# A change to a kernel

A Trainium2 kernel in raw Bass. Each change is traced through the code before it is run; then its result is given, and at the end why.

## The inputs

From the reference program:

~~~python
D_MODEL = 1024
BATCH = 1
SEQ = 512
DEPTH = 2
CHUNK = 64
N_META = 16
N_MIXERS = 2
D_FF = 4 * D_MODEL
EPS = 1e-6
M_HEADS = 8
M_DQK = D_MODEL // (2 * M_HEADS)
M_DV = D_MODEL // M_HEADS
M_QK = M_HEADS * M_DQK
M_V = M_HEADS * M_DV
M_IN = 2 * M_QK + 2 * M_V + 2 * M_HEADS
M_CHUNK = 64
A_HEADS = 8
A_DH = D_MODEL // (2 * A_HEADS)
A_DV = 2 * A_DH
Q_BLOCK = 128
SUBLN_EPS = 1e-5
N_MLSTM = (DEPTH + 1) // 2
N_DIFF = DEPTH // 2
kernel_name = "hybrid_mlstm_diffattn_stream_encoder"
_drawn_inputs = setup_inputs
def setup_inputs(seed: int = 0) -> dict:
    key = jax.random.key(seed)
    ks = jax.random.split(key, 16)
    nrm = jax.random.normal
    f32 = jnp.float32
    x = nrm(ks[0], (BATCH, SEQ, D_MODEL), f32)
    meta_tokens = nrm(ks[1], (N_META, D_MODEL), f32)
    norm_gains = 1.0 + 0.02 * nrm(ks[2], (DEPTH, 2, D_MODEL), f32)
    mlstm_w_in = nrm(ks[3], (N_MLSTM, D_MODEL, M_IN), f32) * D_MODEL ** -0.5
    ig_bias = 0.1 * nrm(ks[4], (N_MLSTM, M_HEADS), f32)
    fg_bias = jnp.linspace(3.0, 6.0, M_HEADS, dtype=f32)[None, :] + 0.1 * nrm(ks[5], (N_MLSTM, M_HEADS), f32)
    mlstm_b_gate = jnp.concatenate([ig_bias, fg_bias], axis=-1)
    mlstm_head_gain = 1.0 + 0.02 * nrm(ks[6], (N_MLSTM, M_V), f32)
    mlstm_w_out = nrm(ks[7], (N_MLSTM, M_V, D_MODEL), f32) * M_V ** -0.5
    diff_w_in = nrm(ks[8], (N_DIFF, D_MODEL, 3 * D_MODEL), f32) * D_MODEL ** -0.5
    diff_lambda = 0.1 * nrm(ks[9], (N_DIFF, 4, A_DH), f32)
    diff_head_gain = 1.0 + 0.02 * nrm(ks[10], (N_DIFF, A_HEADS * A_DV), f32)
    diff_w_out = nrm(ks[11], (N_DIFF, A_HEADS * A_DV, D_MODEL), f32) * (A_HEADS * A_DV) ** -0.5
    mlp_w_up = nrm(ks[12], (DEPTH, D_MODEL, D_FF), f32) * D_MODEL ** -0.5
    mlp_w_down = nrm(ks[13], (DEPTH, D_FF, D_MODEL), f32) * D_FF ** -0.5
    final_gain = 1.0 + 0.02 * nrm(ks[14], (D_MODEL,), f32)
    return {"x": x, "meta_tokens": meta_tokens, "norm_gains": norm_gains,
            "mlstm_w_in": mlstm_w_in, "mlstm_b_gate": mlstm_b_gate,
            "mlstm_head_gain": mlstm_head_gain, "mlstm_w_out": mlstm_w_out,
            "diff_w_in": diff_w_in, "diff_lambda": diff_lambda,
            "diff_head_gain": diff_head_gain, "diff_w_out": diff_w_out,
            "mlp_w_up": mlp_w_up, "mlp_w_down": mlp_w_down, "final_gain": final_gain}
def setup_inputs(seed=0):
    import zlib
    import numpy as np
    out = dict(_drawn_inputs(seed))
    spreads = {}
    factors = {'mlstm_head_gain': 5.08, 'diff_lambda': 8.0, 'diff_head_gain': 7.245, 'final_gain': 2.853}
    for name, (base, spread) in spreads.items():
        noise = np.random.default_rng([zlib.crc32(name.encode()), seed]).standard_normal(out[name].shape)
        drawn = base * np.exp(spread * noise) if base else spread * noise
        out[name] = __import__('jax').numpy.asarray(drawn.astype(out[name].dtype))
    for name, factor in factors.items():
        out[name] = (out[name] * factor).astype(out[name].dtype)
    return out
~~~

## The kernel

This version passes the check below. Parts that the changes do not touch are left out, as marked.

~~~python
from contextlib import ExitStack
import math
import concourse.bass as bass
from concourse import mybir
ALU = mybir.AluOpType
ACT = mybir.ActivationFunctionType
AX = mybir.AxisListType
F32 = mybir.dt.float32
F32R = mybir.dt.float32r
BF16 = mybir.dt.bfloat16
ds = bass.ds
P = 128
D = 1024
NMETA = 16
X = 512
T = NMETA + X
HALF = T // 2
CB = D // P
FF = 4096
GROUPS = FF // D
HEADS = 8
DQK = 64
GATE_COL = 3072
FG_ROW = 32
EPS = 1e-6
SUBLN_EPS = 1e-5
LAMBDA_INIT = 0.8 - 0.6 * math.exp(-0.3)
NEG = -1e30
SCORE_SCALE = DQK ** -0.5
NM_MAX = 28.0
RING = 4
RAW = 2
AHEAD = 2
MISSED = [(7, 6), (14, 12)]
CAME = [(0, 0, 0), (9, 9, 8)]
U_IN0, U_OUT0, U_MLP0 = 0, 24, 32
U_IN1, U_OUT1, U_MLP1 = 96, 120, 128
U_END = 192
ALL = [(0, HALF), (HALF, HALF)]
SEQ = [(NMETA, X)]
B_SUM = 6
B_S0, B_ND = 2, 6
QSPLIT = 256
PIECES = [(0, 0, 256, B_S0, 0), (1, 128, 256, B_S0, 256),
# ... lines 45 to 47 left out
DCOL = [sum(q[2] - q[1] for q in PIECES[:n]) for n in range(len(PIECES) + 1)]
DW = DCOL[-1]
D_FULL = DCOL[-2]
P_BANKS = [(B_S0, 384, 0), (B_S0 + 1, 416, 384), (B_S0 + 2, 272, 800), (B_S0 + 3, 272, 1072)]
P_CUTS = [(0, 800), (800, D_FULL), (D_FULL, DW)]
DIAG = [(DCOL[0], 128), (DCOL[1], 128), (DCOL[5], 128), (DCOL[3], 128), (DCOL[6], 16)]
B_SC, B_TR1, B_PV1 = (2, 4), 6, 7
LAST_BANKS = [0, 1, 2, 3, 0, 1, 0, 1]
OUT_BANKS = [(4, 5), (6, 7), (2, 3), (1, 0)]
# ... lines 57 to 59 left out
def wait(eng, sem, value):
    if not isinstance(value, int) or value > 0:
        eng.wait_ge(sem, value)
def heads_loop(eng, lead, step, tail=1):
    pairs = (HEADS - 1 - lead) // 2
    for h in range(-lead, 1):
        step(h, h % 2, h // 2)
    with eng.Fori(0, pairs) as i:
        step(i * 2 + 1, 1, i)
        step(i * 2 + 2, 0, i + 1)
    for h in range(2 * pairs + 1, HEADS + tail):
        step(h, h % 2, h // 2)
def exists(h):
    return not isinstance(h, int) or 0 <= h < HEADS
def program(nc, a, out):
    with ExitStack() as ctx:
        cursor = [(nc.sbuf_base + 63) // 64 * 64]
        limit = nc.sbuf_usable_end
        def place(name, shape, dt, where, end):
            size = 2 if dt == BF16 else 4
            for n in shape[1:]:
                size *= n
            size = (size + 31) // 32 * 32
            assert where[0] + size <= end, (name, where[0] + size - end)
            t = nc.alloc_sbuf_tensor_at(name, shape, dt, offset=where[0])
            where[0] += size
            return t
        def new(name, shape, dt=F32):
            return place(name, shape, dt, cursor, limit)
# ... lines 89 to 156 left out
        vth1 = [place(f"vth1{par}", [P, 4, P], F32R, w0, limit) for par in range(2)]
        vtl1 = [place(f"vtl1{par}", [P, 4, P], F32R, w0, limit) for par in range(2)]
        vmeta = [place(f"vmeta{par}", [96, P], F32R, w0, limit) for par in range(2)]
# ... lines 160 to 162 left out
        att_meta = place("att_meta", [96, X], F32R, w0, limit)
# ... lines 164 to 174 left out
        ps = ctx.enter_context(nc.psum_tensor("ps", [P, 8, 512], F32))
        gate_rows = nc.dram_tensor("gate_rows", [2 * HEADS, T], F32).ap()
        def sem(name):
            return ctx.enter_context(nc.semaphore(name))
        def sems(names):
            return [sem(n) for n in names.split()]
        raw_in = [sem(f"raw_in{i}") for i in range(RAW)]
        mrow_in = [sem(f"mrow_in{i}") for i in range(2)]
        nrow_in = [sem(f"nrow_in{i}") for i in range(2)]
        small_in, gains_in, more_in, meta_come, lamv_in, m_sent, nm_sent, out_sent = sems("small_in gains_in more_in meta_come lamv_in m_sent nm_sent out_sent")
        ones_made, consts, ident_made, gain_t, gain_rd, gw_zero, gwh_done, gw_ready = sems(
            "ones_made consts ident_made gain_t gain_rd gw_zero gwh_done gw_ready")
        x_t, hx_rd, meta_t0, hm_rd = sems("x_t hx_rd meta_t0 hm_rd")
        split_hi, split_lo, unit_done, evac = sems("split_hi split_lo unit_done evac")
        h_ready, yh_done, y_ready, sq_done, acc_done, sum_done, ln_done, rb_ready = sems(
            "h_ready yh_done y_ready sq_done acc_done sum_done ln_done rb_ready")
        relu_done, sqa_done, ah_done, a_ready = sems("relu_done sqa_done ah_done a_ready")
        gate_mm, gate_dve, gate_act, u_t, ucol_rd = sems("gate_mm gate_dve gate_act u_t ucol_rd")
        sq_hi, sq_lo, sq_hi1, sq_lo1 = sems("sq_hi sq_lo sq_hi1 sq_lo1")
        p_done, ph_done, vh_done, vl_done = sems("p_done ph_done vh_done vl_done")
        stack_hi, stack_lo, v_t, dpre, dexp, dready, emn_done = sems(
            "stack_hi stack_lo v_t dpre dexp dready emn_done")
        s_done, p_ready, pv_done, den_done, num_rd, den_sq, x_rd, ssq_done, t_rd = sems(
            "s_done p_ready pv_done den_done num_rd den_sq x_rd ssq_done t_rd")
        lsig, w_done, hln_done, e_done, rs_rd, z_mul, zh_rd, z_ready = sems(
            "lsig w_done hln_done e_done rs_rd z_mul zh_rd z_ready")
        x_in = [sem(f"x_in{i}") for i in range(4)]
        unit_in = [sem(f"unit_in{i}") for i in range(3)]
        half_in = sem("half_in")
        qhi_done, qlo_done, khi_done, klo_done, v_t1, vt_rd1, meta_t, meta_rd = sems(
            "qhi_done qlo_done khi_done klo_done v_t1 vt_rd1 meta_t meta_rd")
        pv_done1, pv_rd1, ssq_done1, hln_done1, rs_rd1, z_mul1, zh_rd1 = sems(
            "pv_done1 pv_rd1 ssq_done1 hln_done1 rs_rd1 z_mul1 zh_rd1")
        sc_done = [sem(f"sc_done{c}") for c in range(2)]
        max_done = [sem(f"max_done{c}") for c in range(2)]
        exp_done = [sem(f"exp_done{c}") for c in range(2)]
        rden_rd, e1_rd, attn_rd, at_t, at_rd, atl_rd = sems("rden_rd e1_rd attn_rd at_t at_rd atl_rd")
        mask_base, mask_half, mask_made, qm_done, vtl_rd1, metal_rd = sems(
            "mask_base mask_half mask_made qm_done vtl_rd1 metal_rd")
        lam_dve, lam_act = sems("lam_dve lam_act")
        hg_done, fsum, fln, frs, fmul_act, fmul_dve = sems("hg_done fsum fln frs fmul_act fmul_dve")
        out_t = [sem(f"out_t{i}") for i in range(2)]
        w_in0, w_in1 = a["mlstm_w_in"][0], a["diff_w_in"][0]
        w_out0, w_out1 = a["mlstm_w_out"][0], a["diff_w_out"][0]
        def columns(w, c0, n):
            return w.rearrange("(k p) m -> p k m", p=P)[:, :, ds(c0, n)]
        def halves(t):
            return t.rearrange("p (s n) -> p s n", s=2)
        def banks(u, spans):
            b = 2 * (u % 2)
            return ps[:, b:b + 2, 0:HALF] if len(spans) == 2 else ps[:, u % 4, 0:X]
        def tokens(t, spans):
            return halves(t) if len(spans) == 2 else t[:, NMETA:T]
# ... lines 228 to 230 left out
            def load_x(j):
                sp.dma_start(xin[:, :, 256 * j:256 * j + 256],
                             a["x"][0].rearrange("(i p) d -> p i d", p=P)[:, :, 256 * j:256 * j + 256]).then_inc(x_in[j], 16)
# ... lines 234 to 239 left out
            def load(slot, src, split=None):
                if split is not None:
                    sp.wait_ge(split_lo, split)
                sp.dma_start(raw[:, slot, :, :], src).then_inc(raw_in[slot], 16)
            def load_unit(slot, src, split):
                sp.wait_ge(split_lo, split)
                sp.dma_start(raw[:, slot // 2, :, P * (slot % 2):P * (slot % 2) + P], src).then_inc(unit_in[slot], 16)
            def load_halves(w, c0, c1):
                sp.dma_start(raw[:, 0, :, 0:DQK], columns(w, c0, DQK)).then_inc(unit_in[0], 16)
                sp.dma_start(raw[:, 0, :, DQK:P], columns(w, c1, DQK)).then_inc(half_in, 16)
            def head0(h, split):
                for j in range(3):
                    if split is not None:
                        sp.wait_ge(split_lo, split + j)
                    elif j > 0:
                        load_x(j + 1)
                    if j == 0:
                        load_halves(w_in0, h * DQK, h * DQK + D // 2)
                    else:
                        sp.dma_start(raw[:, j // 2, :, P * (j % 2):P * (j % 2) + P],
                                     columns(w_in0, h * P + D * j, P)).then_inc(unit_in[j], 16)
            def out_weights(w, base):
                if base == U_OUT0:
                    sp.wait_ge(split_lo, base - 2)
                    load_halves(w, 0, DQK)
                else:
                    load_unit(0, columns(w, 0, P), base - 2)
                load_unit(1, columns(w, P, P), base - 1)
                load(1, columns(w, 256, 256), base)
                for j in range(2):
                    load(j, columns(w, 512 + 256 * j, 256), base + 4 + 2 * j - 2)
            def mlp(layer, base):
                up = a["mlp_w_up"][layer]
                down = a["mlp_w_down"][layer].rearrange("(g k p) m -> g p k m", k=CB, p=P)
                with sp.Fori(0, GROUPS) as g:
                    for j in range(4):
                        load(j % 2, columns(up, g * D + 256 * j, 256), g * 16 + (base + 2 * j - 2))
                    for j in range(4):
                        src = down[ds(g, 1), :, :, 256 * j:256 * j + 256].rearrange("g p k m -> p (g k) m")
                        load(j % 2, src, g * 16 + (base + 8 + 2 * j - 2))
# ... lines 280 to 295 left out
        def _(pool):
# ... lines 297 to 319 left out
            def m_row(n, p):
                pool.dma_start(mbc[p][:, :], gate_rows[ds(n, 1), :].broadcast_to([P, T])).then_inc(mrow_in[p], 16)
            def nm_row(n, p):
                pool.dma_start(nmbc[p][:, :], gate_rows[ds(n + HEADS, 1), :].broadcast_to([P, T])).then_inc(nrow_in[p], 16)
# ... lines 324 to 342 left out
            nc.gpsimd.memset(qmask[0:64, :], NEG)
            nc.gpsimd.memset(kmask[0:64, :], 1.0).then_inc(mask_base, 1)
            for par in range(2):
                nc.gpsimd.memset(vmeta[par][:, :].bitcast(F32), 0.0).then_inc(mask_made, 1)
            pool.wait_ge(mask_base, 1)
            nc.gpsimd.affine_select(out=qmask[0:64, :], in_=qmask[0:64, :], compare_op=ALU.is_ge, fill=0.0, base=0,
                                    pattern=[[1, X]], channel_multiplier=-P)
            nc.gpsimd.affine_select(out=kmask[0:64, :], in_=kmask[0:64, :], compare_op=ALU.is_ge, fill=0.0,
                                    base=-NMETA - 64, pattern=[[1, T]], channel_multiplier=-P).then_inc(mask_base, 1)
            pool.wait_ge(mask_base, 2)
            nc.gpsimd.affine_select(out=qmask[0:64, :], in_=qmask[0:64, :], compare_op=ALU.is_ge, fill=0.0, base=63,
                                    pattern=[[-1, X]], channel_multiplier=P)
            nc.gpsimd.affine_select(out=kmask[0:64, :], in_=kmask[0:64, :], compare_op=ALU.is_ge, fill=0.0,
                                    base=NMETA + P - 1, pattern=[[-1, T]], channel_multiplier=P).then_inc(mask_base, 1)
            pool.wait_ge(mask_half, 1)
            for par in (1, 0):
                if par == 0:
                    pool.wait_ge(unit_done, U_IN1)
                for c in range(2):
                    b1 = 64 - 64 * c
                    nc.gpsimd.tensor_copy(qm[par][c][b1:b1 + 64, :], qmask[b1:b1 + 64, :]).then_inc(mask_made, 1)
                    nc.gpsimd.tensor_copy(khm[par][c][b1:b1 + 64, :], kmask[b1:b1 + 64, :]).then_inc(mask_made, 1)
            pool.wait_ge(mask_made, 10)
            nc.gpsimd.memset(att_meta[:, :].bitcast(F32), 0.0).then_inc(mask_made, 1)
            with pool.Fori(0, HEADS) as i:
                pool.wait_ge(sq_hi1, i + 1)
# ... lines 369 to 371 left out
        def _(act):
            def copy(o, i, scale=1.0):
                return nc.scalar.activation(o, i, ACT.Copy, scale=scale)
            def split(u, k, layer):
                if isinstance(u, int) and u >= U_END:
                    return
                if k % 2 == 0:
                    missed = 16 * MISSED[layer][k // 2]
                    act.wait_ge(raw_in[k // 2], (u - k) * 4 + (16 - missed))
                wait(act, unit_done, u - RING + 1)
                copy(wh[:, k, :, :], raw[:, k // 2, :, P * (k % 2):P * (k % 2) + P]).then_inc(split_hi, 1)
            def split_unit(u, j, layer, head):
                act.wait_ge(unit_in[j], head * 16 + (CAME[layer][j] + 1) * 16)
                if layer == 0 and j == 0:
                    act.wait_ge(half_in, head * 16 + 16)
                wait(act, unit_done, u - 2)
                copy(wh[:, j, :, :], raw[:, j // 2, :, P * (j % 2):P * (j % 2) + P]).then_inc(split_hi, 1)
            def norm_prep(n, b, spans):
                t0 = spans[0][0]
                copy(yh[:, b, t0:T], h[:, b, t0:T], gains[:, 8 * n + b:8 * n + b + 1]).then_inc(yh_done, 1)
                wait(act, acc_done, 8 * n + b if n > 0 else b - 1)
                sq = tbuf if n == 0 and b % 2 else abuf
                nc.scalar.activation(sq[:, t0:T], h[:, b, t0:T], ACT.Square).then_inc(sq_done, 1)
            def norm_factor(n, spans, bank=B_SUM):
                act.wait_ge(sum_done, n + 1)
                src = ps[:, bank:bank + 2, 0:HALF] if len(spans) == 2 else ps[:, bank, 0:X]
                nc.scalar.activation(tokens(rb[:, :], spans), src, ACT.Ln, bias=eps_d[:, 0:1], scale=1.0 / D).then_inc(ln_done, 1)
                act.wait_ge(ln_done, n + 1)
                nc.scalar.activation(tokens(rb[:, :], spans), tokens(rb[:, :], spans), ACT.Exp, scale=-0.5).then_inc(rb_ready, 1)
# ... lines 401 to 424 left out
            def decays(n1, par):
                act.wait_ge(dpre, n1 + 1)
                d = dmat
                nc.scalar.activation(d[:, 0:D_FULL], d[:, 0:D_FULL], ACT.Exp, scale=-1.0)
                nc.scalar.activation(d[0:16, D_FULL:DW], d[0:16, D_FULL:DW], ACT.Exp, scale=-1.0).then_inc(dexp, 1)
            def row(par, pair):
                act.wait_ge(nrow_in[1 - par], pair * 16 + 16 * (par + 1))
                nc.scalar.activation(nmbc[1 - par][:, :], nmbc[1 - par][:, :], ACT.Exp, scale=2.0).then_inc(emn_done, 1)
# ... lines 433 to 503 left out
            def out_product(layer, base, n, spans):
                for k in range(8):
                    if k < 6:
                        split(base + k + 4, k % 4, layer)
                    act.wait_ge(h_ready, base_h(n) + k + 1)
                    norm_prep(n, k, spans)
            def base_h(n):
                return 8 * (n - 1)
            def up_units(layer, base, g_all, spans, factor=None):
                t0 = spans[0][0]
                for k in range(8):
                    split(base + (k + AHEAD), (k + AHEAD) % 4, layer)
                    if factor is not None and k == 0:
                        norm_factor(factor, spans)
                    act.wait_ge(relu_done, g_all * 8 + (k + 1))
                    nc.scalar.activation(abuf[:, t0:T], tbuf[:, t0:T], ACT.Square).then_inc(sqa_done, 1)
                    nc.scalar.activation(ah[:, k, t0:T], tbuf[:, t0:T], ACT.Square).then_inc(ah_done, 1)
# ... lines 521 to 547 left out
            mlp(0, U_MLP0, ALL)
            split_unit(U_IN1 + 2, 2, 1, 0)
            norm_factor(2, ALL)
            def scores(n, i, c):
                act.wait_ge(max_done[c], n + 1)
                if c == 0:
                    wait(act, attn_rd, n - 1)
                w = NMETA + P * (i + 1)
                b = B_SC[c]
                src = ps[:, b, 0:w] if i < 3 else ps[:, b:b + 2, 0:HALF]
                e = es[c][i % 2]
                dst = e[:, 0:w] if i < 3 else halves(e[:, :])
                nc.scalar.activation(dst, src, ACT.Exp, bias=stat[:, i % 2, c:c + 1],
                                     accum_out=stat[:, i % 2, 2 + c:3 + c]).then_inc(exp_done[c], 1)
            def turned(hd, n, i):
                act.wait_ge(at_t, n + 1)
                if i == 0:
                    wait(act, pv_done1, hd)
                copy(ath[:, 0:i + 1, P * i:P * (i + 1)],
                     ps[:, B_TR1, 0:P * (i + 1)].rearrange("p (s t) -> p s t", t=P)).then_inc(at_rd, 1)
            def keys_hi(par, c):
                b0, b1 = 64 * c, 64 - 64 * c
                k = kf1[b0:b0 + 64, :]
                copy(khm[1 - par][c][b0:b0 + 64, :], k)
                copy(klh[1 - par][c][b1:b1 + 64, :], k).then_inc(khi_done, 1)
            def step1(hd, par, pair):
                n1 = hd + 1
                if exists(hd - 1):
                    turned(hd - 1, hd * 4 - 1, 3)
                if exists(hd):
                    scores(hd * 4, 0, 0)
                    scores(hd * 4, 0, 1)
                if exists(hd):
                    act.wait_ge(v_t1, hd + 1)
                    copy(vth1[par][:, :, :], ps[:, B_TR1, :].rearrange("p (s e) -> p s e", e=P))
                    copy(vmeta[par][0:16, :], ps[0:16, B_TR1 + 1, 0:P])
                    copy(vmeta[par][32:48, :], ps[0:16, B_TR1 + 1, 0:P]).then_inc(vt_rd1, 1)
                    if exists(n1):
                        split_unit(n1 * 3 + (U_IN1 + 2), 2, 1, n1)
                    else:
                        act.wait_ge(unit_done, U_OUT1)
                        split(U_OUT1 + 2, 2, 1)
                if exists(hd - 1):
                    act.wait_ge(meta_t, hd)
                    copy(att_meta[0:16, :], ps[0:NMETA, B_TR1, :])
                    copy(att_meta[64:80, :], ps[0:NMETA, B_TR1, :]).then_inc(meta_rd, 1)
                if exists(hd):
                    for c in range(2):
                        scores(hd * 4 + 1, 1, c)
                if exists(hd - 1):
                    act.wait_ge(pv_done1, hd)
                    wait(act, z_ready, hd + (HEADS - 1))
                    copy(zf[:, :], ps[:, B_PV1, :], gains[:, ds(hd + 39, 1)])
                    nc.scalar.activation(abuf[:, NMETA:T], ps[:, B_PV1, :], ACT.Square).then_inc(pv_rd1, 1)
                    act.wait_ge(pv_rd1, hd)
                    copy(sqh1[:, :], abuf[:, NMETA:T]).then_inc(sq_hi1, 1)
                if exists(hd):
                    turned(hd, hd * 4, 0)
                if exists(n1):
                    act.wait_ge(evac, n1 * 3 + (U_IN1 + 1))
                    wait(act, sc_done[1], hd * 4)
                    for c in range(2):
                        b0 = 64 * c
                        last = copy(qst[1 - par][c][b0:b0 + 64, :], qf1[b0:b0 + 64, NMETA:T], SCORE_SCALE)
                    last.then_inc(qhi_done, 1)
                    for c in range(2):
                        b0 = 64 * c
                        last = copy(qm[1 - par][c][b0:b0 + 64, :], qf1[b0:b0 + 64, NMETA:T], SCORE_SCALE)
                    last.then_inc(qm_done, 1)
                    split_unit(n1 * 3 + (U_IN1 + 3), 0, 1, n1 + 1)
                elif exists(hd):
                    split(U_OUT1 + 3, 3, 1)
                if exists(hd):
                    for c in range(2):
                        scores(hd * 4 + 2, 2, c)
                    turned(hd, hd * 4 + 1, 1)
                if exists(n1):
                    act.wait_ge(evac, n1 * 3 + (U_IN1 + 2))
                    keys_hi(par, 0)
                if exists(hd):
                    for c in range(2):
                        scores(hd * 4 + 3, 3, c)
                if exists(n1):
                    keys_hi(par, 1)
                if exists(hd):
                    turned(hd, hd * 4 + 2, 2)
                if exists(hd - 1):
                    act.wait_ge(ssq_done1, hd)
                    nc.scalar.activation(acc[:, NMETA:T], ps[:, B_PV1, :], ACT.Ln, bias=eps_s[:, 0:1]).then_inc(hln_done1, 1)
                    act.wait_ge(hln_done1, hd)
                    nc.scalar.activation(acc[:, NMETA:T], acc[:, NMETA:T], ACT.Exp, scale=-0.5).then_inc(rs_rd1, 1)
                if exists(n1):
                    split_unit(n1 * 3 + (U_IN1 + 4), 1, 1, n1 + 1)
                if exists(hd - 1):
                    act.wait_ge(z_mul1, hd)
                    copy(ah[:, ds(hd - 1, 1), NMETA:T].rearrange("p o t -> p (o t)"), zf[:, :]).then_inc(zh_rd1, 1)
            heads_loop(act, 1, step1)
            out_product(1, U_OUT1, 3, SEQ)
            mlp(1, U_MLP1, SEQ)
            act.wait_ge(fsum, 1)
# ... lines 648 to 655 left out
        def _(dve):
            V = nc.vector
            def split(u, k):
                if isinstance(u, int) and u >= U_END:
                    return
                dve.wait_ge(split_hi, u + 1)
                V.tensor_tensor(wl[:, k, :, :], raw[:, k // 2, :, P * (k % 2):P * (k % 2) + P],
                                wh[:, k, :, :].bitcast(F32), ALU.subtract).then_inc(split_lo, 1)
            def norm_prep(n, b, spans):
                t0 = spans[0][0]
                dve.wait_ge(yh_done, 8 * n + b + 1)
                V.scalar_tensor_tensor(yl[:, b, t0:T], h[:, b, t0:T], gains[:, 8 * n + b:8 * n + b + 1],
                                       yh[:, b, t0:T].bitcast(F32), ALU.mult, ALU.subtract).then_inc(y_ready, 1)
                dve.wait_ge(sq_done, 8 * n + b + 1)
                if b == 0:
                    V.tensor_copy(acc[:, t0:T], abuf[:, t0:T]).then_inc(acc_done, 1)
                else:
                    dve.wait_ge(acc_done, 8 * n + b)
                    V.tensor_tensor(acc[:, t0:T], acc[:, t0:T], abuf[:, t0:T], ALU.add).then_inc(acc_done, 1)
            def scaled(u, k, spans, dest, src=None):
                dve.wait_ge(unit_done, u + 1)
                V.tensor_tensor(tokens(dest, spans), src or banks(k, spans), tokens(rb[:, :], spans), ALU.mult).then_inc(evac, 1)
            dve.wait_ge(gain_t, 1)
            V.tensor_copy(gains[:, 0:32], ps[:, 6, 0:32]).then_inc(gain_rd, 1)
            def x_out(c):
                dve.wait_ge(x_t, c + 1)
                V.tensor_copy(h[:, c, NMETA:T], ps[:, 4 + c % 2, :]).then_inc(hx_rd, 1)
# ... lines 683 to 723 left out
            def blk(t, j):
                return t[:, ds(j, 1), :].rearrange("p o t -> p (o t)")
            def exponents(n1, par, pair):
                wait(dve, p_ready, n1)
                dve.wait_ge(mrow_in[1 - par], pair * 16 + 16 * (par + 1))
                for n, (j, t0, t1, _, _) in enumerate(PIECES):
                    rows = TILES0[j][1]
                    last = V.tensor_scalar(dmat[0:rows, DCOL[n]:DCOL[n + 1]], mbc[1 - par][0:rows, t0:t1],
                                           ucol[0:rows, j, ds(n1, 1)], 0.0, ALU.subtract, ALU.max)
                last.then_inc(dpre, 1)
# ... lines 734 to 815 left out
            def residual(u, k, b, spans, ready=None, src=None):
                dve.wait_ge(unit_done, u + 1)
                ins = V.tensor_tensor(tokens(h[:, b, :], spans), src or banks(k, spans), tokens(h[:, b, :], spans), ALU.add)
                ins.then_inc(evac, 1)
                if ready is not None:
                    dve.wait_ge(evac, u + 1)
                    V.nop().then_inc(h_ready, 1)
            def out_product(base, n, spans):
                for k in range(8):
                    residual(base + k, k, k, spans, ready=n, src=ps[:, 2 * (k % 4):2 * (k % 4) + 2, 0:HALF] if n == 1 else None)
                    if k < 6:
                        split(base + k + 4, k % 4)
                    norm_prep(n, k, spans)
# ... lines 829 to 841 left out
            def down_units(base, spans):
                for k in range(8):
                    split(base + (k + AHEAD), (k + AHEAD) % 4)
                    residual(base + k, k, k, spans)
# ... lines 846 to 876 left out
            dve.wait_ge(lam_dve, 4)
            dve.wait_ge(mask_base, 3)
            V.tensor_copy(qmask[64:128, :], qmask[0:64, :])
            V.tensor_copy(kmask[64:128, :], kmask[0:64, :]).then_inc(mask_half, 1)
            mlp(0, U_MLP0, ALL)
            split(U_IN1 + 2, 2)
            dve.wait_ge(rb_ready, 3)
            def maxima(n, i):
                for c in range(2):
                    dve.wait_ge(sc_done[c], n + 1)
                    w = NMETA + P * (i + 1)
                    if i < 3:
                        V.tensor_reduce(stat[:, i % 2, c:c + 1], ps[:, B_SC[c], 0:w], AX.X, ALU.max,
                                        negate=True).then_inc(max_done[c], 1)
                    else:
                        V.tensor_reduce(stat[:, i % 2, c:c + 1], ps[:, B_SC[c]:B_SC[c] + 2, 0:HALF], AX.XY, ALU.max,
                                        negate=True).then_inc(max_done[c], 1)
            def weights(hd, n, i):
                w = NMETA + P * (i + 1)
                dve.wait_ge(exp_done[0], n + 1)
                dve.wait_ge(exp_done[1], n + 1)
                V.reciprocal(stat[:, i % 2, 4:6], stat[:, i % 2, 2:4]).then_inc(rden_rd, 1)
                dve.wait_ge(rden_rd, n + 1)
                e = es[0][i % 2], es[1][i % 2]
                V.tensor_scalar(e[1][:, 0:w], e[1][:, 0:w], stat[:, i % 2, 5:6], lam[:, 4:5], ALU.mult, ALU.mult).then_inc(e1_rd, 1)
                dve.wait_ge(e1_rd, n + 1)
                wait(dve, at_t, n - 3)
                if i == 0:
                    wait(dve, meta_t, hd)
                V.scalar_tensor_tensor(attn[:, i, 0:w], e[0][:, 0:w], stat[:, i % 2, 4:5], e[1][:, 0:w],
                                       ALU.mult, ALU.add).then_inc(attn_rd, 1)
            def keys_lo(n1, par, c):
                dve.wait_ge(khi_done, n1 * 2 + (c + 1))
                b0 = 64 * c
                V.tensor_tensor(klh[1 - par][c][b0:b0 + 64, :], kf1[b0:b0 + 64, :],
                                khm[1 - par][c][b0:b0 + 64, :].bitcast(F32), ALU.subtract).then_inc(klo_done, 1)
            def turned_lo(n, i):
                dve.wait_ge(at_rd, n + 1)
                V.tensor_tensor(atl[:, 0:i + 1, P * i:P * (i + 1)],
                                ps[:, B_TR1, 0:P * (i + 1)].rearrange("p (s t) -> p s t", t=P),
                                ath[:, 0:i + 1, P * i:P * (i + 1)].bitcast(F32), ALU.subtract).then_inc(atl_rd, 1)
            def values_lo(hd, par):
                dve.wait_ge(vt_rd1, hd + 1)
                V.tensor_tensor(vtl1[par][:, :, :], ps[:, B_TR1, :].rearrange("p (s e) -> p s e", e=P),
                                vth1[par][:, :, :].bitcast(F32), ALU.subtract)
                V.tensor_tensor(vmeta[par][64:80, :], ps[0:16, B_TR1 + 1, 0:P],
                                vmeta[par][0:16, :].bitcast(F32), ALU.subtract).then_inc(vtl_rd1, 1)
            def meta_lo(hd):
                dve.wait_ge(meta_rd, hd + 1)
                V.tensor_tensor(att_meta[32:48, :], ps[0:NMETA, B_TR1, :],
                                att_meta[0:16, :].bitcast(F32), ALU.subtract).then_inc(metal_rd, 1)
            def step1(hd, par, pair):
                n1 = hd + 1
                if exists(hd):
                    maxima(hd * 4, 0)
                if exists(hd - 1):
                    turned_lo(hd * 4 - 1, 3)
                if exists(hd):
                    values_lo(hd, par)
                    weights(hd, hd * 4, 0)
                if exists(n1) and exists(hd):
                    split(n1 * 3 + (U_IN1 + 2), 2)
                elif exists(hd):
                    split(U_OUT1 + 2, 2)
                if exists(hd - 1):
                    meta_lo(hd - 1)
                if exists(hd):
                    maxima(hd * 4 + 1, 1)
                    weights(hd, hd * 4 + 1, 1)
                if exists(n1):
                    scaled(n1 * 3 + U_IN1, 0, SEQ, qf1[:, :],
                           ps[:, 4 if isinstance(hd, int) and hd < 0 else B_Q1, :])
                if exists(hd):
                    turned_lo(hd * 4, 0)
                if exists(n1):
                    split(n1 * 3 + (U_IN1 + 3), 0)
                    dve.wait_ge(qhi_done, n1 + 1)
                    for c in range(2):
                        b0, b1 = 64 * c, 64 - 64 * c
                        last = V.scalar_tensor_tensor(qst[1 - par][c][b1:b1 + 64, :], qf1[b0:b0 + 64, NMETA:T], SCORE_SCALE,
                                                      qst[1 - par][c][b0:b0 + 64, :].bitcast(F32), ALU.mult, ALU.subtract)
                    last.then_inc(qlo_done, 1)
                elif exists(hd):
                    split(U_OUT1 + 3, 3)
                if exists(hd):
                    maxima(hd * 4 + 2, 2)
                    weights(hd, hd * 4 + 2, 2)
                    turned_lo(hd * 4 + 1, 1)
                if exists(n1):
                    scaled(n1 * 3 + (U_IN1 + 1), 0, ALL, kf1[:, :])
                if exists(hd):
                    maxima(hd * 4 + 3, 3)
                if exists(n1):
                    keys_lo(n1, par, 0)
                if exists(hd):
                    weights(hd, hd * 4 + 3, 3)
                if exists(n1):
                    keys_lo(n1, par, 1)
                if exists(hd):
                    turned_lo(hd * 4 + 2, 2)
                if exists(hd - 1):
                    dve.wait_ge(rs_rd1, hd)
                    V.tensor_tensor(zf[:, :], zf[:, :], acc[:, NMETA:T], ALU.mult).then_inc(z_mul1, 1)
                if exists(n1):
                    wait(dve, v_t1, n1)
                    scaled(n1 * 3 + (U_IN1 + 2), 0, ALL, vf1[:, :],
                           ps[:, 2:4, 0:HALF] if isinstance(hd, int) and hd < 0 else None)
                    split(n1 * 3 + (U_IN1 + 4), 1)
                if exists(hd - 1):
                    dve.wait_ge(zh_rd1, hd)
                    V.tensor_tensor(blk(al, hd - 1)[:, NMETA:T], zf[:, :], blk(ah, hd - 1)[:, NMETA:T].bitcast(F32),
                                    ALU.subtract).then_inc(z_ready, 1)
            heads_loop(dve, 1, step1)
            out_product(U_OUT1, 3, SEQ)
            mlp(1, U_MLP1, SEQ)
            dve.wait_ge(frs, 1)
            for i in range(4):
# ... lines 994 to 996 left out
        def _(pe):
# ... lines 998 to 1011 left out
            def unit(u, k, mh, ml, spans, block_wait=None):
                if len(spans) == 2:
                    blocks(u, k % 4, mh, ml, spans, 2 * (k % 2), u - 1, block_wait=block_wait)
                else:
                    blocks(u, k % 4, mh, ml, spans, k % 4, u - 3, block_wait=block_wait)
            def mean_squares(n, spans, bank=B_SUM):
                pe.wait_ge(acc_done, 8 * n + 8)
                for s, (t0, w) in enumerate(spans):
                    last = mm(ps[:, bank + s, 0:w], ones, acc[:, t0:t0 + w], start=True, stop=True)
                last.then_inc(sum_done, 1)
            def y_block(n):
                return lambda kb: pe.wait_ge(y_ready, 8 * n + kb + 1)
            def z_block(layer):
                return lambda kb: pe.wait_ge(z_ready, HEADS * layer + kb + 1)
            def part0(n1, j, kb0, kb1):
                first = isinstance(n1, int) and n1 == 0
                if first and j == 2:
                    pe.wait_ge(ln_done, 1)
                blocks(n1 * 3 + j, j, yh, yl, ALL, 2 * j if first else 0, 0 if first else n1 * 3 + j, kb0, kb1)
            def out_part0(k, kb0, kb1):
                if kb0 == 0 and k > 0:
                    pe.wait_ge(p_ready, HEADS)
                blocks(U_OUT0 + k, k, ah, al, ALL, 2 * k, U_OUT0, kb0, kb1, z_block(0))
            def weighted(par, passes, done):
                seen = set()
                for n, (j, t0, t1, _, _) in enumerate(PIECES):
                    rows = TILES0[j][1]
                    b, c = (B_ND, t0) if t1 <= QSPLIT else (B_ND + 1, t0 - QSPLIT)
                    for i, (what, lo) in enumerate(passes):
                        p = (plo if lo else phi)[0:rows, DCOL[n]:DCOL[n + 1]]
                        last = mm(ps[:, b, c:c + t1 - t0], what(rows, j), p, start=(b not in seen),
                                  stop=(n in (1, len(PIECES) - 1) and i == len(passes) - 1))
                        seen.add(b)
                last.then_inc(done, 1)
# ... lines 1046 to 1105 left out
            def turn_x(c):
                pe.wait_ge(x_in[c // 2], 16)
                wait(pe, hx_rd, c - 1)
                for i in range(4):
                    last = nc.tensor.transpose(ps[:, 4 + c % 2, P * i:P * (i + 1)], xin[:, i, P * c:P * (c + 1)], ident[:, :])
                last.then_inc(x_t, 1)
# ... lines 1112 to 1151 left out
                def group(u0, g, first=False):
                    for k in range(8):
                        unit(u0 + k, k, yh, yl, spans, y_block(2 * layer + 1) if first and k == 0 else None)
                        if first and k == 0:
                            mean_squares(2 * layer + 1, spans)
                    for k in range(8):
                        unit(u0 + (8 + k), k, ah, al, spans,
                             (lambda kb: pe.wait_ge(a_ready, g * 8 + (kb + 1))) if k == 0 else None)
# ... lines 1160 to 1162 left out
            mlp(0, U_MLP0, ALL)
            def part(n1, j, kb0, kb1, block_wait=None):
                free = n1 * 3 + (U_IN1 + (-2, 0, 2)[j])
                first = isinstance(n1, int) and n1 == 0
                bank = B_Q1 if j == 0 else 0
                if first:
                    free, bank = (U_IN1 - 1, U_IN1 - 1, U_IN1)[j], (4, 0, 2)[j]
                blocks(n1 * 3 + (U_IN1 + j), j, yh, yl, SEQ if j == 0 else ALL, bank, free, kb0, kb1, block_wait)
            def scores(n, i, par):
                w = NMETA + P * (i + 1)
                cuts = [(0, w)] if i < 3 else ALL
                for c in range(2):
                    wait(pe, exp_done[c], n)
                    tile = slice(P * i, P * (i + 1))
                    for s, (t0, w_) in enumerate(cuts):
                        o = ps[:, B_SC[c] + s, 0:w_]
                        mm(o, qm[par][c][:, tile], khm[par][c][:, t0:t0 + w_], start=True, stop=False)
                        last = mm(o, qst[par][c][:, tile], klh[par][c][:, t0:t0 + w_], start=False, stop=True)
                    last.then_inc(sc_done[c], 1)
            def turn(n, i):
                pe.wait_ge(attn_rd, n + 1)
                wait(pe, atl_rd, n)
                for s in range(i + 1):
                    last = nc.tensor.transpose(ps[:, B_TR1, P * s:P * (s + 1)],
                                               attn[:, i, NMETA + P * s:NMETA + P * (s + 1)], ident[:, :])
                last.then_inc(at_t, 1)
            def output(n, par):
                pe.wait_ge(metal_rd, n + 1)
                mm(ps[:, B_PV1, :], vmeta[par][:, :], att_meta[:, :], start=True, stop=False)
                for s in range(4):
                    for m, (v, w) in enumerate(((vth1, ath), (vth1, atl), (vtl1, ath))):
                        last = mm(ps[:, B_PV1, P * s:X], v[par][:, s, :], w[:, s, P * s:X], start=False,
                                  stop=(s == 3 and m == 2))
                last.then_inc(pv_done1, 1)
            def turn_meta(n):
                pe.wait_ge(vtl_rd1, min(n + 2, HEADS) if isinstance(n, int) else n + 2)
                pe.wait_ge(atl_rd, n * 4 + 4)
                for i in range(4):
                    last = nc.tensor.transpose(ps[0:NMETA, B_TR1, P * i:P * (i + 1)], attn[:, i, 0:NMETA], ident[:, :])
                last.then_inc(meta_t, 1)
            def squares(n):
                pe.wait_ge(pv_rd1, n + 1)
                pe.wait_ge(sq_lo1, n + 1)
                for m, sq in enumerate((sqh1, sql1)):
                    last = mm(ps[:, B_PV1, :], head_mean[:, :], sq[:, :], start=(m == 0), stop=(m == 1))
                last.then_inc(ssq_done1, 1)
            def out_part(k, kb0, kb1):
                if kb0 == 0 and k == 2:
                    pe.wait_ge(exp_done[0], 4 * HEADS)
                blocks(U_OUT1 + k, k, ah, al, SEQ, k, U_OUT1, kb0, kb1, z_block(1))
            def step1(hd, par, pair):
                n1, nxt = hd + 1, exists(hd + 1)
                last_head = isinstance(hd, int) and hd == HEADS - 1
                if exists(hd):
                    pe.wait_ge(qlo_done, n1)
                    pe.wait_ge(qm_done, n1)
                    pe.wait_ge(klo_done, n1 * 2)
                    if isinstance(hd, int) and hd == 0:
                        pe.wait_ge(mask_made, 11)
                        pe.wait_ge(evac, U_IN1 + 3)
                    scores(hd * 4, 0, par)
                if not exists(hd) and exists(hd - 1):
                    out_part(2, 0, 6)
                if exists(hd - 1):
                    turn(hd * 4 - 1, 3)
                if nxt:
                    if isinstance(hd, int) and hd < 0:
                        part(n1, 0, 0, CB, y_block(2))
                        mean_squares(2, ALL)
                    else:
                        part(n1, 0, 0, 2)
                elif last_head:
                    out_part(0, 0, 3)
                if exists(hd):
                    pe.wait_ge(evac, hd * 3 + (U_IN1 + 3))
                    wait(pe, atl_rd, hd * 4)
                    wait(pe, hln_done1, hd - 1)
                    for s, (t0, w) in enumerate(TILES1):
                        o = ps[:, B_TR1, P * s:P * (s + 1)] if w == P else ps[0:w, B_PV1, 0:P]
                        last = nc.tensor.transpose(o, vf1[:, t0:t0 + w], ident[:, :])
                    last.then_inc(v_t1, 1)
                    if nxt:
                        part(n1, 0, 2, 5)
                    elif last_head:
                        out_part(0, 3, 5)
                if exists(hd - 1):
                    turn_meta(hd - 1)
                    if not exists(hd):
                        out_part(3, 0, 3)
                if exists(hd):
                    if nxt:
                        part(n1, 0, 5, 6)
                    scores(hd * 4 + 1, 1, par)
                if exists(hd - 1):
                    output(hd - 1, 1 - par)
                if exists(hd):
                    if nxt:
                        part(n1, 0, 6, CB)
                    elif last_head:
                        out_part(0, 5, 6)
                        out_part(1, 0, 1)
                    wait(pe, metal_rd, hd)
                    wait(pe, vtl_rd1, hd + 1)
                    turn(hd * 4, 0)
                if nxt:
                    part(n1, 1, 0, 2)
                elif last_head:
                    out_part(1, 1, 3)
                if exists(hd):
                    scores(hd * 4 + 2, 2, par)
                    turn(hd * 4 + 1, 1)
                if nxt:
                    part(n1, 1, 2, CB)
                elif last_head:
                    out_part(1, 3, 5)
                if exists(hd - 1):
                    if not exists(hd):
                        out_part(3, 3, 6)
                if exists(hd):
                    if nxt:
                        pe.wait_ge(evac, n1 * 3 + (U_IN1 + 1))
                    scores(hd * 4 + 3, 3, par)
                if exists(hd - 1):
                    squares(hd - 1)
                if exists(hd):
                    turn(hd * 4 + 2, 2)
                if nxt:
                    part(n1, 2, 0, CB)
                elif last_head:
                    out_part(1, 5, 6)
            heads_loop(pe, 1, step1)
            for k in range(4):
                out_part(k, 6, 7)
            for k in range(4):
                out_part(k, 7, CB)
            for k in range(4, 8):
                unit(U_OUT1 + k, k, ah, al, SEQ)
            mlp(1, U_MLP1, SEQ)
            def turn_out(c, tiles):
                pe.wait_ge(hg_done, c + 1)
                for i in tiles:
                    last = nc.tensor.transpose(ps[:, OUT_BANKS[i][c // 4], P * (c % 4):P * (c % 4 + 1)],
                                               hg[:, c, P * i:P * (i + 1)], ident[:, :])
                    if c % 4 == 3:
                        last.then_inc(out_t[c // 4], 1)
# ... lines 1308 to 1329 left out
_INS = ["x", "meta_tokens", "norm_gains", "mlstm_w_in", "mlstm_b_gate", "mlstm_head_gain", "mlstm_w_out",
        "diff_w_in", "diff_lambda", "diff_head_gain", "diff_w_out", "mlp_w_up", "mlp_w_down", "final_gain"]
_OUTS = [((1, X, D), "float32")]
def kernel(**inputs):
# ... lines 1334 to 1339 left out
    for name in _INS:
        arr = _np.ascontiguousarray(inputs[name])
        arrays[f"in_{name}_dram"] = arr
        args[name] = nc.dram_tensor(f"in_{name}_dram", arr.shape, _mybir.dt.from_np(arr.dtype), kind="ExternalInput").ap()
    shape, dtype = _OUTS[0]
    out = nc.dram_tensor("out_0_dram", shape, _mybir.dt.from_np(_np.dtype(dtype)), kind="ExternalOutput").ap()
# ... lines 1346 to 1349 left out
~~~

## The check

Each version is built for the chip and then run in the instruction-level simulator with its race detector on. The run must end, and the outputs must be finite and agree with the reference within bounds. A version can fail by a data race, a semaphore race, a deadlock, NaN or inf, wrong values, a read of memory that it has not written, or a refusal by the build. The simulator fills memory that was never written with NaN and refuses most reads of bytes that still belong to an earlier tile.

## Change 1, to the kernel above

~~~diff
--- before.py
+++ after.py
@@ -209,8 +209,8 @@
         max_done = [sem(f"max_done{c}") for c in range(2)]
         exp_done = [sem(f"exp_done{c}") for c in range(2)]
         rden_rd, e1_rd, attn_rd, at_t, at_rd, atl_rd = sems("rden_rd e1_rd attn_rd at_t at_rd atl_rd")
-        mask_base, mask_half, mask_made, qm_done, vtl_rd1, metal_rd = sems(
-            "mask_base mask_half mask_made qm_done vtl_rd1 metal_rd")
+        mask_base, mask_half, mask_made, qm_done, vtl_rd1, metal_rd, vm_rd1, vm_dup, meta_dup = sems(
+            "mask_base mask_half mask_made qm_done vtl_rd1 metal_rd vm_rd1 vm_dup meta_dup")
         lam_dve, lam_act = sems("lam_dve lam_act")
         hg_done, fsum, fln, frs, fmul_act, fmul_dve = sems("hg_done fsum fln frs fmul_act fmul_dve")
         out_t = [sem(f"out_t{i}") for i in range(2)]
@@ -579,9 +579,10 @@
                     scores(hd * 4, 0, 1)
                 if exists(hd):
                     act.wait_ge(v_t1, hd + 1)
-                    copy(vth1[par][:, :, :], ps[:, B_TR1, :].rearrange("p (s e) -> p s e", e=P))
-                    copy(vmeta[par][0:16, :], ps[0:16, B_TR1 + 1, 0:P])
-                    copy(vmeta[par][32:48, :], ps[0:16, B_TR1 + 1, 0:P]).then_inc(vt_rd1, 1)
+                    copy(vth1[par][:, :, :], ps[:, B_TR1, :].rearrange("p (s e) -> p s e", e=P)).then_inc(vt_rd1, 1)
+                    copy(vmeta[par][0:16, :], ps[0:16, B_TR1 + 1, 0:P]).then_inc(vm_rd1, 1)
+                    act.wait_ge(vm_rd1, hd + 1)
+                    copy(vmeta[par][32:48, :], vmeta[par][0:16, :].bitcast(F32)).then_inc(vm_dup, 1)
                     if exists(n1):
                         split_unit(n1 * 3 + (U_IN1 + 2), 2, 1, n1)
                     else:
@@ -589,8 +590,9 @@
                         split(U_OUT1 + 2, 2, 1)
                 if exists(hd - 1):
                     act.wait_ge(meta_t, hd)
-                    copy(att_meta[0:16, :], ps[0:NMETA, B_TR1, :])
-                    copy(att_meta[64:80, :], ps[0:NMETA, B_TR1, :]).then_inc(meta_rd, 1)
+                    copy(att_meta[0:16, :], ps[0:NMETA, B_TR1, :]).then_inc(meta_rd, 1)
+                    act.wait_ge(meta_rd, hd)
+                    copy(att_meta[64:80, :], att_meta[0:16, :].bitcast(F32)).then_inc(meta_dup, 1)
                 if exists(hd):
                     for c in range(2):
                         scores(hd * 4 + 1, 1, c)
@@ -610,6 +612,11 @@
                         b0 = 64 * c
                         last = copy(qst[1 - par][c][b0:b0 + 64, :], qf1[b0:b0 + 64, NMETA:T], SCORE_SCALE)
                     last.then_inc(qhi_done, 1)
+                if exists(hd):
+                    for c in range(2):
+                        scores(hd * 4 + 2, 2, c)
+                    turned(hd, hd * 4 + 1, 1)
+                if exists(n1):
                     for c in range(2):
                         b0 = 64 * c
                         last = copy(qm[1 - par][c][b0:b0 + 64, :], qf1[b0:b0 + 64, NMETA:T], SCORE_SCALE)
@@ -617,20 +624,15 @@
                     split_unit(n1 * 3 + (U_IN1 + 3), 0, 1, n1 + 1)
                 elif exists(hd):
                     split(U_OUT1 + 3, 3, 1)
-                if exists(hd):
-                    for c in range(2):
-                        scores(hd * 4 + 2, 2, c)
-                    turned(hd, hd * 4 + 1, 1)
                 if exists(n1):
                     act.wait_ge(evac, n1 * 3 + (U_IN1 + 2))
                     keys_hi(par, 0)
                 if exists(hd):
                     for c in range(2):
                         scores(hd * 4 + 3, 3, c)
+                    turned(hd, hd * 4 + 2, 2)
                 if exists(n1):
                     keys_hi(par, 1)
-                if exists(hd):
-                    turned(hd, hd * 4 + 2, 2)
                 if exists(hd - 1):
                     act.wait_ge(ssq_done1, hd)
                     nc.scalar.activation(acc[:, NMETA:T], ps[:, B_PV1, :], ACT.Ln, bias=eps_s[:, 0:1]).then_inc(hln_done1, 1)
@@ -919,6 +921,7 @@
                 dve.wait_ge(vt_rd1, hd + 1)
                 V.tensor_tensor(vtl1[par][:, :, :], ps[:, B_TR1, :].rearrange("p (s e) -> p s e", e=P),
                                 vth1[par][:, :, :].bitcast(F32), ALU.subtract)
+                dve.wait_ge(vm_rd1, hd + 1)
                 V.tensor_tensor(vmeta[par][64:80, :], ps[0:16, B_TR1 + 1, 0:P],
                                 vmeta[par][0:16, :].bitcast(F32), ALU.subtract).then_inc(vtl_rd1, 1)
             def meta_lo(hd):
@@ -928,38 +931,31 @@
             def step1(hd, par, pair):
                 n1 = hd + 1
                 if exists(hd):
-                    maxima(hd * 4, 0)
-                if exists(hd - 1):
-                    turned_lo(hd * 4 - 1, 3)
-                if exists(hd):
                     values_lo(hd, par)
                     weights(hd, hd * 4, 0)
+                if exists(hd - 1):
+                    meta_lo(hd - 1)
                 if exists(n1) and exists(hd):
                     split(n1 * 3 + (U_IN1 + 2), 2)
                 elif exists(hd):
                     split(U_OUT1 + 2, 2)
-                if exists(hd - 1):
-                    meta_lo(hd - 1)
                 if exists(hd):
                     maxima(hd * 4 + 1, 1)
-                    weights(hd, hd * 4 + 1, 1)
                 if exists(n1):
                     scaled(n1 * 3 + U_IN1, 0, SEQ, qf1[:, :],
                            ps[:, 4 if isinstance(hd, int) and hd < 0 else B_Q1, :])
                 if exists(hd):
+                    weights(hd, hd * 4 + 1, 1)
                     turned_lo(hd * 4, 0)
+                    maxima(hd * 4 + 2, 2)
                 if exists(n1):
-                    split(n1 * 3 + (U_IN1 + 3), 0)
                     dve.wait_ge(qhi_done, n1 + 1)
                     for c in range(2):
                         b0, b1 = 64 * c, 64 - 64 * c
                         last = V.scalar_tensor_tensor(qst[1 - par][c][b1:b1 + 64, :], qf1[b0:b0 + 64, NMETA:T], SCORE_SCALE,
                                                       qst[1 - par][c][b0:b0 + 64, :].bitcast(F32), ALU.mult, ALU.subtract)
                     last.then_inc(qlo_done, 1)
-                elif exists(hd):
-                    split(U_OUT1 + 3, 3)
-                if exists(hd):
-                    maxima(hd * 4 + 2, 2)
+                if exists(hd):
                     weights(hd, hd * 4 + 2, 2)
                     turned_lo(hd * 4 + 1, 1)
                 if exists(n1):
@@ -968,6 +964,9 @@
                     maxima(hd * 4 + 3, 3)
                 if exists(n1):
                     keys_lo(n1, par, 0)
+                    split(n1 * 3 + (U_IN1 + 3), 0)
+                elif exists(hd):
+                    split(U_OUT1 + 3, 3)
                 if exists(hd):
                     weights(hd, hd * 4 + 3, 3)
                 if exists(n1):
@@ -981,6 +980,10 @@
                     wait(dve, v_t1, n1)
                     scaled(n1 * 3 + (U_IN1 + 2), 0, ALL, vf1[:, :],
                            ps[:, 2:4, 0:HALF] if isinstance(hd, int) and hd < 0 else None)
+                    maxima(n1 * 4, 0)
+                if exists(hd):
+                    turned_lo(hd * 4 + 3, 3)
+                if exists(n1):
                     split(n1 * 3 + (U_IN1 + 4), 1)
                 if exists(hd - 1):
                     dve.wait_ge(zh_rd1, hd)
@@ -1188,6 +1191,8 @@
                 last.then_inc(at_t, 1)
             def output(n, par):
                 pe.wait_ge(metal_rd, n + 1)
+                pe.wait_ge(meta_dup, n + 1)
+                pe.wait_ge(vm_dup, n + 1)
                 mm(ps[:, B_PV1, :], vmeta[par][:, :], att_meta[:, :], start=True, stop=False)
                 for s in range(4):
                     for m, (v, w) in enumerate(((vth1, ath), (vth1, atl), (vtl1, ath))):
@@ -1251,17 +1256,18 @@
                         out_part(3, 0, 3)
                 if exists(hd):
                     if nxt:
-                        part(n1, 0, 5, 6)
+                        part(n1, 0, 5, 7)
                     scores(hd * 4 + 1, 1, par)
-                if exists(hd - 1):
-                    output(hd - 1, 1 - par)
-                if exists(hd):
                     if nxt:
-                        part(n1, 0, 6, CB)
+                        part(n1, 0, 7, CB)
                     elif last_head:
                         out_part(0, 5, 6)
                         out_part(1, 0, 1)
+                if exists(hd - 1):
+                    output(hd - 1, 1 - par)
+                if exists(hd):
                     wait(pe, metal_rd, hd)
+                    wait(pe, meta_dup, hd)
                     wait(pe, vtl_rd1, hd + 1)
                     turn(hd * 4, 0)
                 if nxt:
~~~

### Trace

**Step 1, hunks in order.**
- Semaphores: `vm_rd1`, `vm_dup` and `meta_dup` are added.
- ACT values: `vt_rd1` now sits on the `vth1` copy. `vmeta[0:16]` signals `vm_rd1`, and `vmeta[32:48]` is filled from SBUF (`vm_dup`).
- ACT meta: `meta_rd` sits on the first copy. `att_meta[64:80]` is filled from SBUF (`meta_dup`).
- ACT order: `scores(2)` and `turned(1)` precede the `qm` copies; `turned(2)` precedes `keys_hi(par, 1)`.
- DVE `values_lo`: a wait on `vm_rd1`.
- DVE order: `maxima(n1*4, 0)` and `turned_lo(hd*4+3, 3)` move to the end of the previous step; `meta_lo`, `scaled` q, `weights(1)`, `maxima(2)` and `split(U+3)` move.
- PE: `output` waits for `meta_dup` and `vm_dup`; part q is cut 5–7 and 7–8; `output` follows part q; `turn(hd*4, 0)` waits for `meta_dup`.

**Step 2, the value copies.** Does the earlier `vt_rd1` let two engines meet in one bank? ACT reads bank 6 (`B_TR1`), signals, then reads bank 7 (`B_TR1 + 1`). DVE, after `vt_rd1`, reads bank 6, a different bank. Its bank 7 read comes after `dve.wait_ge(vm_rd1, hd + 1)`, when ACT's only bank 7 read is complete; the copy that follows is SBUF to SBUF. The Trainium skill's PSUM page forbids two engines in one bank and quadrant together, reads included; the two waits keep to that.

PE next writes bank 6 in `turn_meta(hd-1)`, behind `vtl_rd1` ≥ hd+1 (8 at the tail). That increment follows both DVE reads, which follow both ACT reads. Bank 7 is next written by `output`, later on PE.

**Step 3, the duplicates.** Is the source complete? ACT waits on its own `vm_rd1` ≥ hd+1 before reading `vmeta[0:16]`, and on `meta_rd` ≥ hd before reading `att_meta[0:16]`. One increment per head: 1 at head 0, 4 at head 3, 8 at head 7. Start partitions 0, 32 and 64 are quadrant starts. The source is already F32R-rounded, so copying it again keeps the product unchanged: rows 0 hi·hi, 32 hi·lo, 64 lo·hi.

`output(n)` waits for `metal_rd`, `meta_dup` and `vm_dup` at n+1, so all 96 rows are ready; the rest are Pool's zeros, covered by `mask_made` ≥ 11 at head 0. Reuse: `att_meta` for the next head is written after ACT passed `pv_done1`. `vmeta[par]` at hd was last read by `output(hd-2)`, whose `pv_done1` ACT awaited in step hd-1. Ordered.

**Step 4, meta rows.** `meta_lo` reads bank 6 after `meta_rd`, while ACT now touches SBUF only. `turn(hd*4, 0)` rewrites bank 6 after `metal_rd` ≥ hd. Clear.

**Step 5, `maxima(n1*4, 0)` a step early: can it starve anyone?** At hd=-1 it waits for `sc_done` ≥ 1. PE `scores(0)` needs `qlo_done` 1, `qm_done` 1, `klo_done` 2, Pool's `mask_made` ≥ 11 and `evac` ≥ U_IN1+3. DVE has issued q, k, v evacuations and both `keys_lo` before. ACT reaches `qm` and `keys_hi` without `scores`, since head -1 does not exist.

At hd=3 it waits for `sc_done` ≥ 17. PE step 4 begins with that score after part v, and needs `exp_done` ≥ 16, which ACT issued in step 3 before `turned(2)`. At hd=7, n1=8 does not exist, so 32 maxima are issued in all.

Overwriting `stat[:, 0, c]`: the last reader was `scores(2)`, and `weights(2)` already waited for its exps.

**Step 6, `turned_lo(hd*4+3, 3)` at the end of step hd.** It needs `at_rd` ≥ 4hd+4 from ACT's first action in step hd+1, after PE's `turn`. PE issues that turn after `scores(n1*4, 0)`, needing `attn_rd` from `weights(3)` and `atl_rd` from `turned_lo(2)`, both earlier on DVE. ACT's end of step hd needs `z_mul1`, also earlier on DVE.

What sits behind this wait is `split(U+4)` and the z remainder. The split feeds part k of the next step, later on PE than that turn. At hd=7, PE runs `out_part(2, 0, 6)` before turn 31. By the printed `z_block` that needs `z_ready` up to 14, thus heads 0–5, and head 5's remainder is in DVE step 6. No cycle there. `blocks` is left out; its waits are taken from the arguments.

**Step 7, a middle head, hd=3, in the new order.** PE: scores1, q 7–8, output, turn0, k 0–2, scores2, turn1, k 2–8, scores3, squares, turn2, v. DVE: values, weights0, meta_lo, split, max1, scaled q, weights1, lo0, max2, qlo, weights2, lo1, scaled k, max3, keys_lo0, split, weights3, keys_lo1, lo2.

Scaled q waits for q 7–8, now ahead of `output`, and scores1 needs only exp 0. Turn0 needs weights0 and meta_lo, both before. ACT scores2 waits for max2, which needs lo0, hence ACT `turned(0)`, earlier on ACT. Weights1 needs ACT scores1, earlier. DVE `qlo` needs `qhi_done`, which ACT issues before scores2. Turn1 needs weights1 and lo0, both before max2. ACT `turned(2)` now precedes `keys_hi(1)`: turn2 needs weights2 and lo1, neither behind `keys_lo1`. `weights3` needs ACT scores3, which precedes `turned(2)`. `split(U+3)` needs ACT's split after `qm`, waiting for unit q and for the weight load on `unit_in[0]`. Every wait points backward.

**Step 8, buffers under that order.** `es[c][0]` rewritten by scores2: `wait(act, attn_rd, n - 1)` gives 4hd+1, weights0 complete. `max2` writes stat slot 0 after weights0; `max3` writes slot 1 after weights1. `qf1` is read late by the `qm` copies; it is one buffer with `vf1`, and its next write, scaled v, follows DVE's `khi_done` wait in `keys_lo`, which ACT signals after those copies. `atl` slot rewrites follow ACT `turned(0)` behind `pv_done1`. `vf1` keeps its `v_t1` wait.

**Step 9, part q bank.** `B_Q1` lies in left-out lines. Scaled q still precedes scores3 through `evac`, and part q still follows `scores(0)`'s wait on all previous exps; scores1 between the pieces was already interleaved there. Split order, and so `split_lo` counting, stays U+2, U+3, U+4.

**Step 10, weighing.** No fault was found. The riskiest new access is DVE's bank 7 read beside ACT's, closed by `dve.wait_ge(vm_rd1, hd + 1)`; the riskiest order is `turned_lo(3)` ahead of `split(U+4)`, closed by PE needing that split only in part k of the next step. The forecast is a pass, with residual doubt over the left-out `blocks`.

Verdict before the run: it passes the check (chance of passing: 88 in 100).

### Result

The version passed the check. It also gave the right result on a Trainium2 chip.

## Why change 1 passed

A near version failed with a data race:

~~~text
PsumBankConflict: PSUM bank conflict (core 0): DVE READ(ps) and the earlier Activation READ(ps) both use PSUM bank 6, partitions 0-31, and nothing orders them: the earlier instruction is Activation instruction #466 and engine DVE is only synchronized with Activation instructions through #465.
Prior Instruction I-1431 : ACT Activation out=[dt.float32r@att_meta_142_set+32768:[[512, 16], [1, 512]]] in=[dt.float32@ps_set+3072:[[4096, 16], [1, 512]], 0, 1, 0] func=ActivationFunctionType.Copy  update:S[meta_dup]++1
[cut]
~~~

From that version to this one:

~~~diff
--- before.py
+++ after.py
@@ -210,6 +210,6 @@
         exp_done = [sem(f"exp_done{c}") for c in range(2)]
         rden_rd, e1_rd, attn_rd, at_t, at_rd, atl_rd = sems("rden_rd e1_rd attn_rd at_t at_rd atl_rd")
-        mask_base, mask_half, mask_made, qm_done, vtl_rd1, metal_rd, vm_rd1, meta_dup = sems(
-            "mask_base mask_half mask_made qm_done vtl_rd1 metal_rd vm_rd1 meta_dup")
+        mask_base, mask_half, mask_made, qm_done, vtl_rd1, metal_rd, vm_rd1, vm_dup, meta_dup = sems(
+            "mask_base mask_half mask_made qm_done vtl_rd1 metal_rd vm_rd1 vm_dup meta_dup")
         lam_dve, lam_act = sems("lam_dve lam_act")
         hg_done, fsum, fln, frs, fmul_act, fmul_dve = sems("hg_done fsum fln frs fmul_act fmul_dve")
@@ -581,6 +581,7 @@
                     act.wait_ge(v_t1, hd + 1)
                     copy(vth1[par][:, :, :], ps[:, B_TR1, :].rearrange("p (s e) -> p s e", e=P)).then_inc(vt_rd1, 1)
-                    copy(vmeta[par][0:16, :], ps[0:16, B_TR1 + 1, 0:P])
-                    copy(vmeta[par][32:48, :], ps[0:16, B_TR1 + 1, 0:P]).then_inc(vm_rd1, 1)
+                    copy(vmeta[par][0:16, :], ps[0:16, B_TR1 + 1, 0:P]).then_inc(vm_rd1, 1)
+                    act.wait_ge(vm_rd1, hd + 1)
+                    copy(vmeta[par][32:48, :], vmeta[par][0:16, :].bitcast(F32)).then_inc(vm_dup, 1)
                     if exists(n1):
                         split_unit(n1 * 3 + (U_IN1 + 2), 2, 1, n1)
@@ -591,5 +592,6 @@
                     act.wait_ge(meta_t, hd)
                     copy(att_meta[0:16, :], ps[0:NMETA, B_TR1, :]).then_inc(meta_rd, 1)
-                    copy(att_meta[64:80, :], ps[0:NMETA, B_TR1, :]).then_inc(meta_dup, 1)
+                    act.wait_ge(meta_rd, hd)
+                    copy(att_meta[64:80, :], att_meta[0:16, :].bitcast(F32)).then_inc(meta_dup, 1)
                 if exists(hd):
                     for c in range(2):
@@ -1191,4 +1193,5 @@
                 pe.wait_ge(metal_rd, n + 1)
                 pe.wait_ge(meta_dup, n + 1)
+                pe.wait_ge(vm_dup, n + 1)
                 mm(ps[:, B_PV1, :], vmeta[par][:, :], att_meta[:, :], start=True, stop=False)
                 for s in range(4):
~~~

The place most easily broken is the early `meta_rd`. DVE's `meta_lo` waits only on it before reading `ps[0:NMETA, B_TR1, :]`, so after that increment ACT must not read bank 6 on those partitions until `meta_lo` is done.

In the near version the first copy carried `meta_rd`, while `copy(att_meta[64:80, :], ps[0:NMETA, B_TR1, :]).then_inc(meta_dup, 1)` still read the bank. The message names that copy (output `att_meta`, input `ps_set+3072`, and 3072/512 is bank 6) as Activation #466, with DVE synchronized only through #465. The DVE reader is cut off; it is likely `meta_lo`. The rule that two engines may not use one bank and quadrant together, reads included, is in the message and on the Trainium skill's PSUM page.

Here `copy(att_meta[64:80, :], att_meta[0:16, :].bitcast(F32))` reads SBUF after `act.wait_ge(meta_rd, hd)`, so ACT's bank 6 read ends where the signal fires. The original kernel kept both PSUM copies but put `meta_rd` on the second.

The value path differs: in the near version `vm_rd1` already followed both bank 7 reads, so that fault was not there. In the passing version `output` waits for `meta_dup` and `vm_dup` before reading either duplicate.

The trace in hindsight. Step 4 decided it: "while ACT now touches SBUF only" is the difference the near run exposes. Step 10 instead ranked the bank 7 read as the riskiest access; the near run broke at bank 6.

Step 2 is false in "ACT's only bank 7 read". In a middle step ACT reads bank 7 three more times: the `zf` copy, the `Square` and the `Ln`. They are closed because PE's `turn_meta(hd - 1)` waits for `vtl_rd1` at hd+1 (8 at the tail) before `output`, and those reads wait for `pv_done1` or `ssq_done1` after it.

Steps 6 and 9 rested partly on left-out lines (`blocks`, `B_Q1`). The pass settles those for this run, the reordered waits of steps 5 to 7 included; the chip's right result was reported separately.

To carry over. When a completion signal moves from the last to an earlier of several PSUM reads, check that no later instruction on that engine still reads the bank while the signalled engine reads it, since two reads also conflict.
